# A change to a kernel

A Trainium2 kernel in raw Bass. Each change is traced through the code before it is run; then its result is given, and at the end why.

## The inputs

From the reference program:

~~~python
D_MODEL = 1024
BATCH = 1
SEQ = 512
DEPTH = 2
DEC_BATCH = 8
DEC_SEQ = 1
PAST_LEN = 4096
PAGE_SIZE = 128
N_A_LAYERS = DEPTH // 2
N_B_LAYERS = DEPTH - N_A_LAYERS
N_DENSE = (DEPTH + 1) // 2
N_MOE = DEPTH // 2
DN_HEADS = 6
DN_DK = 128
DN_DV = 128
DN_QK_DIM = DN_HEADS * DN_DK
DN_V_DIM = DN_HEADS * DN_DV
CONV_W = 4
CONV_DIM = 2 * DN_QK_DIM + DN_V_DIM
CHUNK = 64
MLA_HEADS = 6
Q_LORA = 384
KV_LORA = 256
QK_NOPE = 128
QK_ROPE = 64
V_HEAD = 128
ROPE_THETA = 10000.0
Q_BLOCK = 128
MLA_SCALE = (QK_NOPE + QK_ROPE) ** -0.5
N_MEM = 256
MEM_HEADS = 4
MEM_HD = 64
MEM_DIM = MEM_HEADS * MEM_HD
MIX_WIDTH = DN_V_DIM + MEM_DIM
IN_A = CONV_DIM + DN_V_DIM + 2 * DN_HEADS + MEM_DIM
IN_B = Q_LORA + MEM_DIM
D_FF = 2816
N_EXPERTS = 8
TOP_K = 2
D_FF_E = 1408
EPS = 1e-6
kernel_name = "yoco_gdn_mla_memory_decoder_step"
F32 = jnp.float32
~~~

The reference program's inputs, by name, type and shape:

~~~text
x_prompt: float32 [1, 512, 1024]
x_sample: float32 [8, 1, 1024]
cache_mem_k: float32 [2, 8, 256, 4, 64]
cache_mem_v: float32 [2, 8, 256, 4, 64]
cache_ckv: float32 [320, 128, 256]
cache_kpe: float32 [320, 128, 64]
state_delta: float32 [1, 8, 6, 128, 128]
state_conv: float32 [1, 8, 3, 2304]
page_table: int32 [8, 32]
mem_prompt: float32 [1, 256, 1024]
g_mix: float32 [2, 1024]
g_ffn: float32 [2, 1024]
g_final: float32 [1024]
w_in_a: float32 [1, 1024, 3340]
conv_w: float32 [1, 4, 2304]
a_log: float32 [1, 6]
dt_bias: float32 [1, 6]
g_onorm: float32 [1, 128]
w_in_b: float32 [1, 1024, 640]
g_qlora: float32 [1, 384]
w_q_b: float32 [1, 384, 1152]
g_kv: float32 [1024]
w_kv_a: float32 [1024, 320]
g_ckv: float32 [256]
w_uk: float32 [256, 6, 128]
w_uv: float32 [256, 6, 128]
g_mem: float32 [2, 1024]
w_mem_kv: float32 [2, 1024, 512]
w_out: float32 [2, 1024, 1024]
w_gate: float32 [1, 1024, 2816]
w_up: float32 [1, 1024, 2816]
w_down: float32 [1, 2816, 1024]
w_router: float32 [1, 1024, 8]
we_gate: float32 [1, 8, 1024, 1408]
we_up: float32 [1, 8, 1024, 1408]
we_down: float32 [1, 8, 1408, 1024]
~~~

## The kernel

This version passes the check below. Parts that the changes do not touch are left out, as marked.

~~~python
from contextlib import ExitStack
import concourse.bass as bass
from concourse import mybir
F32 = mybir.dt.float32
F32R = mybir.dt.float32r
U8 = mybir.dt.uint8
I32 = mybir.dt.int32
ALU = mybir.AluOpType
ACT = mybir.ActivationFunctionType
X = mybir.AxisListType.X
P = 128
D = 1024
KT = D // P
S = 512
NB = 8
T = S + NB
HALF = T // 2
HALVES = [(0, HALF), (HALF, T)]
NT = S // P
H = 6
HD = 128
CW = 4
QKV = 3 * H
CONV = QKV * HD
IN_A = CONV + H * HD + 2 * H + 256
MEM = 256
# ... lines 27 to 29 left out
KV = 256
ROPE = 64
QH = HD + ROPE
QHP = KV + ROPE
# ... lines 34 to 37 left out
PAGES = 32
GP = 8
NG = PAGES // GP
GROUPS = NB * NG
PSLOTS = 8
CHUNKS = GROUPS // 2
# ... lines 44 to 50 left out
GC = GP * QB
WS = 11
DS = 4
DENSE_WS = 8
GU_HIGH, D_HIGH = WS - DENSE_WS, 2
DENSE_USES = [len(range(s, 2 * FB, DENSE_WS)) for s in range(WS)]
# ... lines 57 to 65 stand in the diff
EX_LOADS = 2 * EX_PAIRS + 1
EX_AHEAD = 4
# ... lines 68 to 77 left out
LENGTH_AT = [4, 6, 8, 10, 12, 14, 16] + [QKV + i for i in range(2 * H - 7)]
# ... lines 79 to 90 left out
def build(nc, a, o):
    (y_prompt, y_sample, p_delta, p_conv, p_ckv, p_kpe, p_mem_k, p_mem_v, s_delta, s_conv, s_ckv, s_kpe) = o
    with ExitStack() as ctx:
# ... lines 94 to 100 left out
        def rounded(name, shape, over, at=0):
            return nc.alloc_sbuf_tensor_at(name, [P] + list(shape), F32R, offset=base[over] + at)[:]
# ... lines 103 to 106 left out
        hT = fixed("hT", [P, KT, T])
# ... lines 108 to 183 left out
        arena_bytes = 102960
        arena = fixed("arena", [P, arena_bytes // 4])
        def place(at, *shape):
            n = 1
            for s in shape:
                n *= s
            assert at % 4 == 0 and at + 4 * n <= arena_bytes, (at, shape)
            v = arena[:, at // 4:at // 4 + n]
            if len(shape) == 2:
                v = v.rearrange("p (a b) -> p a b", a=shape[0])
            if len(shape) == 3:
                v = v.rearrange("p (a b c) -> p a b c", a=shape[0], b=shape[1])
            return v, at + 4 * n
        xtok, q = place(0, 5, D)
        gtok, q = place(q, D)
        cvtok, q = place(q, CONV)
        mtok, q = place(q, 2, D)
# ... lines 201 to 207 stand in the diff
        gdn0 = q
        U, q = place(q, 2, UW + 1)
# ... lines 210 to 218 left out
        cout, _ = place(q, 2, 512)
        EG, q = place(q, S)
        DT, q = place(q, S)
        t1, _ = place(q, S)
# ... lines 223 to 233 stand in the diff
        d_ring, q = place(D_RING, DS, FB * P)
        def placed(name, q, *shape):
            _, end = place(q, *shape)
            return rounded(name, shape, "arena", q), end
        actH, q = placed("actH", 0, FB, T)
        actL, q = placed("actL", q, FB, T)
        hH, q = placed("hH", q, KT, T)
        hL = rounded("hL", [KT, T], "hT")
        d_high, q = placed("d_high", q, D_HIGH, FB * P)
        sg, q = place(q, 2, T)
        down_sum, q = place(q, 2, HALF)
        assert q <= D_RING
        square0, _ = place(0, KT, T)
        stream0, _ = place(FB * T * 4, KT, T)
        square1, _ = place(2 * FB * T * 4, KT, T)
# ... lines 249 to 253 left out
        back, _ = place(q, 10, D)
        htok, _ = place(q, 5, D)
# ... lines 256 to 277 left out
        after_mq1 = q
# ... lines 279 to 283 left out
        assert q - after_mq1 >= 4 * (TSLOTS - 1) * GP * QHP
# ... lines 285 to 288 left out
        mla0 = q
# ... lines 290 to 293 left out
        sq1, q = place(q, 3, T)
        rot, q = place(q, T)
# ... lines 296 to 302 stand in the diff
        Pa, q = place(q, NT, S)
        PTa, q = place(q, NT, S)
        page_slots, after_pages = place(mla0, PSLOTS - NG, GP * QHP)
        q = after_pages
        turned_last, after_pages = place(q, GP * QHP)
# ... lines 308 to 315 stand in the diff
        ring_slots = w_ring.rearrange("p s k c -> p (s k c)")[:, 0:NG * GP * QHP].rearrange("p (s c) -> p s c", s=NG)
        EARLY = NG // 2
        keys1 = w_ring.rearrange("p s k c -> p (s k c)")[:, EARLY * GP * QHP:EARLY * GP * QHP + NB * 2 * MEM].rearrange("p (n t c) -> p n t c", n=NB, t=2)
        assert EARLY * GP * QHP + NB * 2 * MEM <= NG * GP * QHP
        Wq = w_ring.rearrange("p s k c -> p (s k c)")[:, NG * GP * QHP:NG * GP * QHP + 2 * (CB + RB) * QB].rearrange("p (s c) -> p s c", s=2)
        assert NG * GP * QHP + 2 * (CB + RB) * QB <= WS * KT * P
# ... lines 322 to 325 left out
        def mem_space(at):
            Pm, q = place(at, 2, NT, MEM)
# ... lines 328 to 342 left out
        w_loaded = [sem(f"w_loaded{i}") for i in range(WS)]
        w_used = [sem(f"w_used{i}") for i in range(WS)]
# ... lines 345 to 361 left out
        h_ready = sem("h_ready")
# ... lines 363 to 377 left out
        samp_ready = sem("samp_ready")
# ... lines 379 to 382 left out
        on_done = sem("on_done")
# ... lines 384 to 393 left out
        sd_out = sem("sd_out")
# ... lines 395 to 423 left out
        h_high = sem("h_high")
        h_split = sem("h_split")
# ... lines 426 to 442 left out
        groups_used = sem("groups_used")
# ... lines 444 to 465 left out
        w_turn = [0]
        w_order = []
        loops = {}
        split_at = []
        loops["split_skip"] = 0
        top_user = {}
# ... lines 472 to 487 left out
        def filled(eng, key):
            b, _, s, v = result[key]
            eng.wait_ge(s, v)
            return bank[b]
        def bank_of(key):
            return bank[result[key][0]]
        def freed(eng, key):
            b, n, _, _ = result[key]
            eng.wait_ge(bank_free[b], n + 1)
        def weights_block(pe, key, rhs, spans, before=None):
            s = w_turn[0] % WS
            w_turn[0] += 1
            n = w_uses[s]
            w_uses[s] += 1
            w_order.append((key, s, n))
            pe.wait_ge(w_loaded[s], 16 * (n + 1))
            out = [claim(pe, (key, i), (w_used[s], n + 1)) for i in range(len(spans))]
            for kt in range(KT):
                if before is not None:
                    before(kt)
                for i, (lo, hi) in enumerate(spans):
                    mm = pe.matmul(out[i][:, 0:hi - lo], w_ring[:, s, kt, :], rhs[:, kt, lo:hi],
                                   start=(kt == 0), stop=(kt == KT - 1))
            mm.then_inc(w_used[s], 1)
        def split_parts(n):
            s, _, t, _ = split_at[n]
# ... lines 514 to 545 left out
        def expert_loaded(eng, p, m):
            w0, d0, _ = loops["ex_loads"]
            if m < 2 * FB:
                j, _ = gu_load(m)
# ... lines 550 to 556 left out
        def expert_done(eng, p, m, back=0):
            eng.wait_ge(high_free, p * BLOCKS + (EX_HIGH + m + 1 - back * BLOCKS))
        block = ctx.enter_context(nc.Block())
        @block.tensor
        def _(pe):
# ... lines 562 to 569 left out
            def split_block(key, s, t, x_high, x_low, ready=None, late_ready=None):
                n, u = len(split_at), w_uses[s]
                w_uses[s] += 1
                w_order.append((key, s, u))
                split_at.append((s, u, t, top_user.get(t)))
                top_user[t] = s, u
                low, top = w_low[:, s], w_low[:, t]
                pe.wait_ge(split, n + 1 + loops["split_skip"])
                outs = [claim(pe, (key, i), (w_used[s], u + 1))[:, 0:HALF] for i in range(2)]
                for kt in range(KT):
                    if ready is not None:
                        ready(kt)
                    highs = [x_high[:, kt, lo:hi] for lo, hi in HALVES]
                    lows = [x_low[:, kt, lo:hi] for lo, hi in HALVES]
                    if late_ready is None:
                        mm = product(outs, low[:, kt, :], top[:, kt, :], lows, highs, kt == 0, kt == KT - 1)
                    else:
                        for out, x in zip(outs, highs):
                            pe.matmul(out, top[:, kt, :], x, start=(kt == 0), stop=False)
                        for out, x in zip(outs, highs):
                            pe.matmul(out, low[:, kt, :], x, start=False, stop=False)
                if late_ready is not None:
                    for kt in range(KT):
                        late_ready(kt)
                        for out, (lo, hi) in zip(outs, HALVES):
                            mm = pe.matmul(out, top[:, kt, :], x_low[:, kt, lo:hi], start=False, stop=(kt == KT - 1))
                mm.then_inc(w_used[s], 1)
# ... lines 597 to 689 left out
                                   start=True, stop=True)
                mm.then_inc(full(key), 1)
# ... lines 692 to 698 stand in the diff
                    i = LENGTH_AT.index(blk)
                    pe.wait_ge(l2_sq, i + 1)
# ... lines 701 to 723 left out
            pe.wait_ge(cnew_ready, QKV)
            for g in range(5):
                n = min(4, QKV - 4 * g)
                b = claim(pe, ("cn", g))
                for j in range(n):
# ... lines 729 to 737 stand in the diff
            b = claim(pe, "skt")
            for h in range(H):
# ... lines 740 to 744 left out
            def sample_reads(h):
                s = loops["state_slots"][h]
                b = claim(pe, "sk", pinned=7) if h == 0 else bank[7]
                pe.wait_ge(decayed, h + 1)
                for n in range(NB):
# ... lines 750 to 752 left out
                    if n == NB - 2:
                        mm.then_inc(w_used[s], 1)
# ... lines 755 to 961 left out
            def dense_mixer(name, parts):
# ... lines 963 to 967 left out
                for e in range(parts):
                    for k in range(2 * FB):
                        s = k % DENSE_WS
                        _, low, top = block_parts(k)
                        pe.wait_ge(split, SPLIT_DENSE + e * BLOCKS + k + 1)
# ... lines 973 to 975 left out
                        for kt in range(KT):
                            if e == 0 and k == 0:
                                pe.wait_ge(h_split, PARTS_DENSE + kt + 1)
# ... lines 979 to 985 left out
                        mm.then_inc(w_used[s], 1)
                    pe.wait_ge(act_split, e * 2 * FB + 2 * FB + 1)
                    for i in range(KT):
                        _, low, top = block_parts(2 * FB + i)
                        pe.wait_ge(split, SPLIT_DENSE + e * BLOCKS + 2 * FB + i + 1)
# ... lines 991 to 1032 left out
            mem_sample_turn(0)
            mem_out_rows(0, 1)
# ... lines 1035 to 1051 stand in the diff
            while w_turn[0] % WS:
                w_turn[0] += 1
            dense_mixer("dense", DENSE_PARTS)
            def kv_stream(kt):
                pe.wait_ge(h_ready, 2 * KT + kt + 1)
# ... lines 1057 to 1066 left out
            for blk in range(5):
                weights_block(pe, ("b", blk), stream1, HALVES, (lambda kt: pe.wait_ge(h_ready, 3 * KT + kt + 1)) if blk == 0 else None)
# ... lines 1069 to 1127 left out
            for h in range(H):
# ... lines 1129 to 1141 left out
                mm.then_inc(full(("ao", h)), 1)
# ... lines 1143 to 1196 left out
            for c in range(CHUNKS + 2):
# ... lines 1198 to 1217 left out
                if 1 <= c <= CHUNKS:
                    v = c - 1
                    pv = claim(pe, ("pv", v), (groups_used, 2 * v + 2), pinned=6 + v % 2)
                    for i in range(2 * GP):
                        values, _ = page_slot(2 * v + i // GP)
                        t, g = i % GP, i % 4
                        if t == 0:
                            pe.wait_ge(pexpT_ready, 2 * v + i // GP + 1)
                        mm = pe.matmul(pv[g * QB:(g + 1) * QB, 0:KV], pexpT[:, v % 2, i * QB:(i + 1) * QB],
                                       values[:, t * KV:(t + 1) * KV], start=(i < 4), stop=(i >= 2 * GP - 4))
                        if t == GP - 1:
                            mm.then_inc(groups_used, 1)
            lanes[0] = 8
            pe.wait_ge(olat_ready, NB)
            b = claim(pe, "ov")
            for h in range(H):
                for ct in range(2):
# ... lines 1235 to 1241 stand in the diff
            turn[0] = 0
            for hf in range(2):
# ... lines 1244 to 1247 left out
            def lane_parts(kt0):
                square_pair(NORM_FFN1, square2, kt0, 3 * KT + 5)
# ... lines 1250 to 1257 stand in the diff
            lanes[0] = 8
            turn[0] = 0
# ... lines 1260 to 1311 left out
            with pe.Fori(0, PASSES) as p:
                with pe.If(p < n_passes):
                    for m in range(2 * FB):
# ... lines 1315 to 1317 left out
                        _, low, top = expert_parts(m)
                        pe.wait_ge(split, p * BLOCKS + split0 + m + 1)
# ... lines 1320 to 1335 left out
                    for i in range(KT):
                        bk = 4 + i % 2
                        j, half = divmod(i, 2)
                        _, low, top = expert_parts(2 * FB + i)
                        pe.wait_ge(split, p * BLOCKS + split0 + 2 * FB + i + 1)
# ... lines 1341 to 1350 left out
        def _(dve):
# ... lines 1352 to 1356 left out
            def weights_low(n, skip=0):
                raw_block, low, top = split_parts(n)
                dve.wait_ge(high, skip + n + 1)
                dve.tensor_tensor(low, raw_block, top.bitcast(F32), ALU.subtract).then_inc(split, 1)
            def stream_low(low, src, top, nth):
                dve.wait_ge(h_high, nth + 1)
                dve.tensor_tensor(low, src, top.bitcast(F32), ALU.subtract).then_inc(h_split, 1)
            def norm(i, g, nth, new=True):
# ... lines 1365 to 1367 left out
                for kt in range(KT):
                    dve.scalar_tensor_tensor(out=hT[:, kt, :], in0=xT[:, kt, :], scalar=gains[:, kt, GAIN[g]:GAIN[g] + 1],
                                             in1=rstd, op0=ALU.mult, op1=ALU.mult).then_inc(h_ready, 1)
# ... lines 1371 to 1377 left out
            for l in range(2):
                for kt in range(KT):
                    b = filled(dve, ("memT", kt // 2))
                    dve.tensor_scalar(mnT[:, l, kt, :], b[:, (kt % 2) * MEM:(kt % 2 + 1) * MEM],
# ... lines 1382 to 1386 left out
            dve.tensor_copy(convw.rearrange("p a b -> p (a b)"), b[:, 0:QKV * 28]).then_inc(free("convw"), 1)
            for kt in range(KT):
                b = filled(dve, ("xT", kt))
                dve.tensor_copy(xT[:, kt, 0:S], b).then_inc(free(("xT", kt)), 1)
            b = filled(dve, "xTs")
# ... lines 1392 to 1398 stand in the diff
            link(dve.tensor_scalar(page_f, page_f, float(P // GP), run, ALU.mult, ALU.add))
            dve.tensor_copy(page_rows, page_f).then_inc(page_rows_ready, 1)
# ... lines 1401 to 1434 left out
            for blk in range(QKV):
# ... lines 1436 to 1441 left out
                for j in range(CW):
# ... lines 1443 to 1445 left out
                    else:
# ... lines 1447 to 1452 stand in the diff
                    gate_values()
# ... lines 1454 to 1457 left out
                if blk - 2 in LENGTH_AT:
                    unit_length(LENGTH_AT.index(blk - 2))
# ... lines 1460 to 1465 stand in the diff
            dve.tensor_reduce(mask8, ident.rearrange("p (g k) -> p k g", k=QB)[:, QB - NB:QB, :], X, ALU.add)
# ... lines 1467 to 1480 left out
            for grp in range(2):
# ... lines 1482 to 1530 left out
                for c in range(NT):
                    cc = slice(c * P, (c + 1) * P)
                    for i, h in enumerate(heads):
                        b = filled(dve, ("o", h, c))
                        dve.tensor_copy(hT[:, h, cc], b[:, 0:P]).then_inc(free(("o", h, c)), 1)
# ... lines 1536 to 1547 left out
                if grp == 0:
# ... lines 1549 to 1554 left out
                    dve.tensor_tensor(hT[:, 0:H, S:T], sa, read[:, :, :, 0], ALU.add).then_inc(free("sk"), 1)
# ... lines 1556 to 1572 left out
            def mem_keys(l, n):
                _, _, Kb, prod, _ = mem_bufs[l]
# ... lines 1575 to 1591 left out
            def mem_sample_out(l):
# ... lines 1593 to 1601 left out
                dve.engine_nop().then_inc(samp_ready, 1)
# ... lines 1603 to 1622 left out
            def head_norm(h):
                for hf, (lo, hi) in enumerate(HALVES):
                    key = ("onr", h, hf)
                    b = filled(dve, key)
                    dve.tensor_tensor(hT[:, h, lo:hi], hT[:, h, lo:hi], b[:, 0:HALF], ALU.mult).then_inc(free(key), 1)
                freed(dve, ("onr", h, 1))
                freed(dve, ("onr", h, 0))
                dve.engine_nop().then_inc(on_done, 1)
            def to_stream(dst, kt, g):
                dve.tensor_scalar(dst[:, kt, :], xT[:, kt, :], gains[:, kt, GAIN[g]:GAIN[g] + 1], None, ALU.mult).then_inc(h_ready, 1)
            def low_stream(kt):
                dve.wait_ge(h_high, PARTS_DENSE + kt + 1)
                dve.tensor_tensor(hL[:, kt, :], stream0[:, kt, :], hH[:, kt, :].bitcast(F32), ALU.subtract).then_inc(h_split, 1)
# ... lines 1636 to 1639 left out
            def low_part(n):
                raw_block, low, top = block_parts(n % BLOCKS)
                dve.wait_ge(high, SPLIT_DENSE + n + 1)
                dve.tensor_tensor(low, raw_block, top.bitcast(F32), ALU.subtract).then_inc(split, 1)
# ... lines 1644 to 1703 left out
            head_norm(3)
            mem_maxima(0, 3)
# ... lines 1706 to 1718 stand in the diff
                for hf in range(2):
                    add_to_stream((("o", 0, blk), hf), blk, hf)
# ... lines 1721 to 1730 stand in the diff
            freed(dve, ("ssq", NORM_KV, 1))
            link(dve.reciprocal(rstd, rstd))
# ... lines 1733 to 1819 left out
            def turn_rope(G):
# ... lines 1821 to 1823 left out
                _, kpe = page_slot(G)
                dve.transpose(turned[G % TSLOTS][:, GP * KV:GP * QHP], kpe)
            def turn_part(G, part):
                at = slice(part * GP * KV // 2, (part + 1) * GP * KV // 2)
                ckv, _ = page_slot(G)
# ... lines 1829 to 1835 left out
            for c in range(CHUNKS + 2):
# ... lines 1837 to 1885 left out
                if c >= 3 and c % 2:
# ... lines 1887 to 1896 left out
                    freed(dve, ("pvT", done))
                    for ct in range(2):
# ... lines 1899 to 1915 stand in the diff
                freed(dve, (("o", 1, blk), 1))
                to_stream(stream2, blk, NORM_FFN1)
            def over(v):
                return v.unsqueeze(2).to_broadcast([P, 5, NE])
            dve.memset(rtok, 1.0).then_inc(h_ready, 1)
# ... lines 1921 to 1923 left out
            dve.reciprocal(rtok, rtok).then_inc(h_ready, 1)
            dve.wait_ge(h_ready, 5 * KT + 2)
# ... lines 1926 to 1976 left out
            f0, _, _ = loops["experts"]
            split0 = SPLIT_EX
            per = EXPERT_USES
            for g in range(4):
                dve.wait_ge(h_high, PARTS_EX + g + 1)
# ... lines 1982 to 1993 left out
            with dve.Fori(0, PASSES) as p:
                with dve.If(p < n_passes):
                    def low_part(m):
                        raw_block, low, top = expert_parts(m)
                        dve.wait_ge(high, p * BLOCKS + split0 + m + 1)
                        dve.tensor_tensor(low, raw_block, top.bitcast(F32), ALU.subtract).then_inc(split, 1)
# ... lines 2000 to 2017 left out
                    for g in range(4):
                        dve.wait_ge(h_high, p * 4 + PARTS_EX + 4 + g + 1)
# ... lines 2020 to 2048 left out
        def _(act):
# ... lines 2050 to 2057 left out
            def weights_high(n):
                s, u, _, before = split_at[n]
                raw_block, _, top = split_parts(n)
                act.wait_ge(w_loaded[s], 16 * (u + 1))
                if before is not None:
                    act.wait_ge(w_used[before[0]], before[1] + 1)
                act.activation(top, raw_block, ACT.Copy).then_inc(high, 1)
            def stream_high(top, src):
                act.activation(top, src, ACT.Copy).then_inc(h_high, 1)
            def squares(ready):
                for kt in range(KT):
                    ready(kt)
                    act.activation(hT[:, kt, :], xT[:, kt, :], ACT.Square).then_inc(sq_done, 1)
# ... lines 2071 to 2086 left out
            act.activation(memss, memss, ACT.Sqrt, bias=epst[:, 0:1], scale=1.0 / D).then_inc(mem_sq, 1)
            freed(act, "xTs")
            squares(lambda kt: None)
            for l in range(2):
# ... lines 2091 to 2094 left out
                for t in range(2):
                    b = filled(act, ("mtok", l, t))
                    act.activation(mkt[:, l, t, :], b[:, 0:MEM], ACT.Copy)
# ... lines 2098 to 2104 stand in the diff
                y = Y[:, blk % 2, :]
                act.activation(qkv[:, blk, 0:S], y[:, 0:S], ACT.Silu).then_inc(qkv_ready, 1)
                act.activation(qkv[:, blk, S:T], y[:, S + 3::CW], ACT.Silu).then_inc(qkv_ready, 1)
            def l2_root(blk):
# ... lines 2109 to 2111 left out
                for hf, (lo, hi) in enumerate(HALVES):
                    b = filled(act, ("l2", blk, hf))
                    act.activation(nr0[:, blk % 2, lo:hi], b[:, 0:HALF], ACT.Sqrt, bias=epst[:, 1:2] if q else epst[:, 0:1],
# ... lines 2115 to 2120 stand in the diff
                        act.wait_ge(conv_y, CW * (blk - 1))
                        act.wait_ge(cnew_ready, blk - 1)
# ... lines 2123 to 2126 left out
                elif blk < QKV + H:
                    for hf, (lo, hi) in enumerate(HALVES):
                        copy(keys[hf], zs[:, blk - QKV, lo:hi], func=ACT.Silu)
                else:
                    for hf, (lo, hi) in enumerate(HALVES):
                        copy(keys[hf], mq0[:, blk - QKV - H, lo:hi])
# ... lines 2133 to 2164 left out
            act.wait_ge(conv_y, CW * QKV)
            act.wait_ge(cnew_ready, QKV)
            act.wait_ge(qkv_ready, 2 * QKV)
            def decay(h):
                s = loops["state_slots"][h]
                act.wait_ge(w_loaded[s], 16 * (loops["ring_before"][s] + 1))
# ... lines 2171 to 2174 left out
            def mask_keys(part):
                s = loops["mask_slots"][part]
                act.wait_ge(w_used[s], loops["ring_before"][s])
# ... lines 2178 to 2240 left out
            def mem_queries(l):
                b = filled(act, ("mqs", l))
                act.activation(mqst[0:NB, :], b[0:NB, 0:MEM], ACT.Copy).then_inc(free(("mqs", l)), 1)
# ... lines 2244 to 2263 left out
            def high_part(n):
                f0, w0, d0 = loops["dense"]
                e, m = divmod(n, BLOCKS)
                raw_block, _, top = block_parts(m)
                if m < 2 * FB:
                    s = m % DENSE_WS
                    act.wait_ge(w_loaded[s], e * 16 * DENSE_USES[s] + 16 * (w0[s] + m // DENSE_WS + 1))
                else:
                    i = m - 2 * FB
                    act.wait_ge(d_loaded[i % DS], e * 32 + 16 * (d0[i % DS] + i // DS))
                last, back = last_in(GU_HIGH if m < 2 * FB else D_HIGH, m)
                block_used(act, e, last, back)
                if n < GU_HIGH:
                    s = DENSE_WS + (n + 1) % GU_HIGH
                    act.wait_ge(w_used[s], w0[s])
                act.activation(top, raw_block, ACT.Copy).then_inc(high, 1)
# ... lines 2280 to 2296 left out
            def square_of(dst, kt, nth):
                act.wait_ge(h_ready, nth + kt + 1)
                act.activation(dst[:, kt, :], xT[:, kt, :], ACT.Square).then_inc(sq_done, 1)
            freed(act, ("ds", H - 1, NT - 1))
            for h in range(H):
                act.activation(sqb[:, h, :], hT[:, h, :], ACT.Square).then_inc(on_sq, 1)
# ... lines 2303 to 2309 left out
            mem_turned(0, 0)
            mem_exps(0, 2)
# ... lines 2312 to 2331 stand in the diff
            freed(act, (("ckv", 1), 1))
            for j in range(2):
# ... lines 2334 to 2364 left out
            for c in range(CHUNKS):
# ... lines 2366 to 2381 left out
                for half in range(2):
                    for a in range(QUAD):
                        src = pturn[half * QB:(half + 1) * QB, c % 2, :].rearrange("k (t a h) -> k t a h", t=GP, a=QUAD)[:, :, a, :]
# ... lines 2385 to 2408 stand in the diff
            for hf, (lo, hi) in enumerate(HALVES):
                copy((("part", NORM_FFN1), hf), rstd2[:, lo:hi])
            parts("rt_part")
            act.wait_ge(h_ready, 5 * KT + 1)
            b = filled(act, "rt")
            act.activation(rtok[:, 0:NT], b[:, SS_AT:SS_AT + 2 * NT:2], ACT.Sqrt, bias=epst[:, 0:1], scale=1.0 / (QB * D))
            act.activation(rtok[0:NB, NT:NT + 1], b[0:NB, SS_AT + 2 * NT:SS_AT + 2 * NT + 1], ACT.Sqrt, bias=epst[0:NB, 0:1],
                           scale=1.0 / (QB * D)).then_inc(sq_done, 1)
# ... lines 2417 to 2419 left out
            act.wait_ge(h_ready, 5 * KT + 2)
# ... lines 2421 to 2427 left out
            for g in range(4):
                b = filled(act, ("hx", g))
                act.activation(ehH[:, 2 * g:2 * g + 2, :], b[:, 0:2 * SLOTS].rearrange("p (a b) -> p a b", a=2), ACT.Copy).then_inc(h_high, 1)
# ... lines 2431 to 2439 left out
            with act.Fori(0, PASSES) as p:
                with act.If(p < n_passes):
                    def high_part(m):
                        raw_block, _, top = expert_parts(m)
                        expert_loaded(act, p, m)
                        act.wait_ge(high_free, p * BLOCKS + m + 1)
                        act.activation(top, raw_block, ACT.Copy).then_inc(high, 1)
# ... lines 2447 to 2461 left out
                    for g in range(4):
                        act.wait_ge(hx, p * 4 + 4 + g + 1)
                        act.activation(ehH[:, 2 * g:2 * g + 2, :], bank[6 + g % 2][:, 0:2 * SLOTS].rearrange("p (a b) -> p a b", a=2),
                                       ACT.Copy).then_inc(h_high, 1)
# ... lines 2466 to 2482 left out
        def _(pool):
# ... lines 2484 to 2497 left out
            for l in range(2):
                for t in range(2):
                    freed(pool, ("mtok", l, t))
                    pool.dma_start(mem_out_k[l, t], mkt[:, l, t, :]).then_inc(mem_out, 16)
# ... lines 2502 to 2521 left out
            for g in range(5):
                n = min(4, QKV - 4 * g) * P
                cols = slice(g * 512, g * 512 + n)
                freed(pool, ("cn", g))
                pool.dma_start(p_conv[0, 0, :, cols], cout[0:3, g % 2, 0:n]).then_inc(co_out[g % 2], 16)
                pool.dma_start(s_conv[0, :, CW - 2, cols], cout[3:11, g % 2, 0:n]).then_inc(co_out[g % 2], 16)
# ... lines 2528 to 2592 left out
            for s in range(WS):
                if loops["projected"][s]:
                    pool.wait_ge(w_used[s], loops["projected"][s])
# ... lines 2596 to 2607 left out
            for G in range(PSLOTS, GROUPS):
                if G % NG == 0:
                    query_weights(G // NG)
                pool.wait_ge(groups_used, G - PSLOTS + 1)
# ... lines 2612 to 2634 left out
            with pool.Fori(0, PASSES) as p:
                with pool.If(p < n_passes):
                    pool.wait_ge(hx, p * 4 + 4)
                    pool.dma_start(hrow[0:ROWS], pass_rows(p + 1)).then_inc(hrow_in, 16)
                    pool.wait_ge(high_free, p * BLOCKS + EX_HIGH)
# ... lines 2640 to 2664 left out
            pool.wait_ge(sd_out, 16 * H)
# ... lines 2666 to 2668 left out
        def _(sp):
            def load(dst, src, signal):
                sp.dma_start(dst, src).then_inc(signal, 16)
# ... lines 2672 to 2687 left out
            def weights(keys):
                for key in keys:
                    at, s, n = w_order.pop(0)
                    assert at == key
                    if n:
                        sp.wait_ge(w_used[s], n)
# ... lines 2694 to 2705 left out
                    elif kind == "ckv":
                        w = rows(a["w_kv_a"])[:, :, KV:KV + ROPE]
                        sp.dma_start(dst[:, :, 0:ROPE], w).then_inc(tables_in, 16)
                        sp.wait_ge(tables_in, 16)
# ... lines 2710 to 2720 left out
            sp.dma_start(g_ck, a["g_ckv"].rearrange("(k p) -> p k", p=P),
# ... lines 2722 to 2725 left out
            for j in range(GP):
                sp.dma_start(page_rows[j * P // GP:(j + 1) * P // GP, :],
                             a["page_table"].rearrange("n (g j) -> j (n g)", j=GP)[j].partition_broadcast(P // GP),
                             allow_slow_non_contiguous=True).then_inc(table_in, 16)
            weights([("a", i) for i in range(QKV + H + 2)])
# ... lines 2731 to 2737 stand in the diff
                ck = a["cache_mem_k"][l].rearrange("n (t p) h d -> n p t (h d)", p=P)
                for n in range(NB):
                    if n >= 2:
                        sp.wait_ge(kb_in[n % 2], 16 * (NB // 2 * l + n // 2))
# ... lines 2742 to 2747 left out
            def dense_mixer(name, parts, wg, wu, wd):
                f0, w0, d0 = loops[name]
                with sp.Fori(0, parts) as e:
                    for k in range(2 * FB):
                        s = k % DENSE_WS
                        sp.wait_ge(w_used[s], e * DENSE_USES[s] + w0[s] + k // DENSE_WS)
                        load(w_ring[:, s, :, :], (wu if k % 2 else wg)(e, k // 2), w_loaded[s])
                    for i in range(KT):
                        s, r = i % DS, i // DS
                        sp.wait_ge(d_used[s], e * 2 + d0[s] + r)
                        load(d_ring[:, s, :].rearrange("p (f c) -> p f c", f=FB), wd(e, i), d_loaded[s])
            freed(sp, ("ds", H - 1, NT - 1))
            sp.wait_ge(pd_out, 16 * H)
# ... lines 2761 to 2764 left out
            sp.wait_ge(sd_out, 16 * H)
# ... lines 2766 to 2772 left out
            sp.wait_ge(d_used[DS - 1], loops["dense"][2][DS - 1] + 2 * DENSE_PARTS)
# ... lines 2774 to 2781 left out
            for s in range(WS):
                if loops["projected"][s]:
                    sp.wait_ge(w_used[s], loops["projected"][s])
# ... lines 2785 to 2788 left out
            for i in range(KT):
                k = ((i + 1) * KT * P - 1) // (GP * QHP)
                sp.wait_ge(groups_used, max(G for G in range(GROUPS) if G % PSLOTS == k) + 1)
                weights([("o", 1, i)])
            filled(sp, "ov")
            sp.wait_ge(rows_out, 16 * ZFILL)
            sp.wait_ge(ck_out, 16 * 10)
            load(gfin, a["g_final"].partition_broadcast(P), tables_in)
            w0, d0, _ = loops["ex_loads"]
            sp.wait_ge(spread, 160)
            for s in range(WS):
                sp.wait_ge(w_used[s], w0[s])
            sp.wait_ge(routed, 4)
            n_passes = sp.value_load(table[0:1, PASSES:PASSES + 1], min_val=1, max_val=PASSES)
            with sp.Fori(0, PASSES) as p:
                with sp.If(p < n_passes):
# ... lines 2805 to 2807 left out
                    for j in range(EX_LOADS):
                        s, r = j % EX_SLOTS, j // EX_SLOTS
                        sp.wait_ge(w_used[s], p * EX_USES[s] + w0[s] + r)
                        dst, _ = gu_slots[s]
# ... lines 2812 to 2817 left out
                    for s in range(EX_DOWN):
                        sp.wait_ge(d_used[s], p + d0[s])
                        load(down_slots[s][0], columns("we_down", s * 2 * P, (s + 1) * 2 * P), d_loaded[s])
            for t in range(NT + 1):
                sp.wait_ge(normed, t + 1)
# ... lines 2823 to 2826 left out
            sp.wait_ge(y_done, 16 * 5)
# ... lines 2828 to 2879 left out
~~~

## The check

Each version is built for the chip and then run in the instruction-level simulator with its race detector on. The run must end, and the outputs must be finite and agree with the reference within bounds. A version can fail by a data race, a semaphore race, a deadlock, NaN or inf, wrong values, a read of memory that it has not written, or a refusal by the build. The simulator fills memory that was never written with NaN and refuses most reads of bytes that still belong to an earlier tile.

## Change 1, to the kernel above

~~~diff
--- before.py
+++ after.py
@@ -57,9 +57,10 @@
 DENSE_USES[DENSE_WS:] = [0] * GU_HIGH
 BLOCKS = 2 * FB + KT
 SPLIT_AHEAD = 2
-SPLIT_DENSE, PARTS_DENSE = 0, 0
-SPLIT_O1, PARTS_O1 = 60, 8
-SPLIT_EX, PARTS_EX = 68, 17
+SPLIT_A, PARTS_A = 0, 0
+SPLIT_O0, PARTS_O0 = 26, 8
+SPLIT_DENSE, PARTS_DENSE = 34, 16
+SPLIT_EX, PARTS_EX = 94, 24
 EXPERT_USES = [6, 5, 6, 5, 4, 4, 6, 6]
 EX_SLOTS, EX_DOWN, EX_HIGH, EX_OUT = 5, 4, 5, 4
 EX_PAIRS = FB // 2
@@ -201,7 +202,7 @@
         mnT, q = place(q, 2, KT, MEM)
         mscr, q = place(q, D)
         kvT, q = place(q, 2, 4, MEM)
-        mkt, q = place(q, 2, 2, MEM)
+        mkt, mkt_end = place(q, 2, 2, MEM)
         qkv, q = place(0, QKV, T)
         zs, q = place(q, H, T)
         mq0, q = place(q, 2, T)
@@ -223,11 +224,16 @@
         kbg, q = place(q, S)
         vn, q = place(q, 3, P)
         St, q = place(q, 3, P)
+        lmask_at = q
         lmw, q = place(q, 2 * LEVELS * P // 4)
         lmask = lmw.bitcast(U8).rearrange("p (l j) -> p l j", l=2 * LEVELS)
         sqb, q = place(gdn0, H, T)
         nrow, q = place(q, T)
-        Vb0, _ = place(q, NB, 2, MEM)
+        Vb0, vb0_end = place(q, NB, 2, MEM)
+        assert mkt_end + KT * T * 4 <= lmask_at
+        hH0 = rounded("hH0", [KT, T], "arena", mkt_end)
+        oH0 = rounded("oH0", [KT, T], "arena", vb0_end)
+        assert vb0_end + KT * T * 4 <= arena_bytes
         ktok = hT[:, KT - 1, 0:2 * P].rearrange("p (a c) -> p a c", a=2)
         vtok2 = Pm32.rearrange("p (a c) -> p a c", a=2)
         D_RING = arena_bytes // 32 * 32 - DS * FB * P * 4
@@ -296,7 +302,7 @@
         qlr, q = place(q, 3, T)
         rstd2, _ = place(q, T)
         stream1, _ = place(10400, KT, T)
-        square2, _ = place(mla0 + KT * T * 4, KT, T)
+        square2, _ = place(0, KT, T)
         stream2, _ = place(mla0, KT, T)
         knT, q = place(mla0, H, S)
         vtok, q = place(q, NT, H * P)
@@ -308,8 +314,6 @@
         turned3, _ = place(after_mq1, TSLOTS - 1, GP * QHP)
         turned = [turned3[:, k, :] for k in range(TSLOTS - 1)] + [turned_last]
         fourfold, _ = place(0, 4, 4 * QB)
-        oH1, q1 = placed("oH1", 5 * D * 4 - KT * T * 4, KT, T)
-        assert q1 <= after_mq1 + 2 * GP * QHP * 4
         wkT, q = place(q, H, 2 * P)
         wq8, q = place(after_pages, (CB + RB) * NB * H)
         zrow, q = place(q, ZCOLS)
@@ -692,7 +696,10 @@
             pe.wait_ge(lanes_ready, 2)
             lane_sums("ba_part", wba_lanes, hT, lambda kt: pe.wait_ge(h_ready, kt + 1))
             for blk in range(QKV + H + 2):
-                weights_block(pe, ("a", blk), hT, HALVES)
+                if blk == 0:
+                    split_block(("a", blk), 0, DENSE_WS, hH0, hL, lambda kt: pe.wait_ge(h_high, kt + 1), lambda kt: pe.wait_ge(h_split, kt + 1))
+                else:
+                    split_block(("a", blk), blk % DENSE_WS, DENSE_WS + blk % GU_HIGH, hH0, hL)
                 if blk == 0:
                     token_rows("ba", "ba_part", SEL)
                 if blk in LENGTH_AT:
@@ -729,9 +736,9 @@
                     mm = pe.transpose(b[0:11, j * P:(j + 1) * P], cnew[:, 4 * g + j, :], ident)
                 mm.then_inc(full(("cn", g)), 1)
             pe.wait_ge(l2_done, 2 * H)
-            t0 = w_turn[0]
-            loops["mask_slots"] = [(t0 + 3 + i) % WS for i in range(2)]
-            loops["state_slots"] = [(t0 + 5 + h) % WS for h in range(H)]
+            w_turn[0] = 1
+            loops["mask_slots"] = [4, 5]
+            loops["state_slots"] = [6, 7, 8, 9, 10, 0]
             loops["ring_before"] = list(w_uses)
             for s in loops["state_slots"]:
                 w_uses[s] += 1
@@ -1035,17 +1042,14 @@
             mem_sample_back(0)
             mem_sample_out(0)
             def mixed(kt):
-                if kt < H:
-                    pe.wait_ge(on_done, kt + 1)
-                else:
-                    freed(pe, ("mo", 0, 1))
-                    pe.wait_ge(samp_ready, 1)
+                pe.wait_ge(h_split, PARTS_O0 + kt + 1)
+            top_user.clear()
             lanes[0] = 6
             turn[0] = 2
             for hf in range(2):
                 claim(pe, (("part", NORM_FFN0), hf), pinned=6 + hf)
             for blk in range(KT):
-                weights_block(pe, ("o", 0, blk), hT, HALVES, mixed if blk == 0 else None)
+                split_block(("o", 0, blk), 1 + blk, 9 + blk % 2, oH0, hL, mixed if blk == 0 else None)
                 if blk in (3, 5, 7):
                     square_pair(NORM_FFN0, square0, blk - 3, KT)
             lanes[0] = 8
@@ -1235,7 +1239,10 @@
                     mm = pe.matmul(b[:, h * NB:(h + 1) * NB], wuv[:, ct, h * P:(h + 1) * P], olat[:, ct, h * NB:(h + 1) * NB],
                                    start=(ct == 0), stop=(ct == 1))
             mm.then_inc(full("ov"), 1)
-            top_user.clear()
+            freed(pe, "ov")
+            freed(pe, ("ao", H - 1))
+            freed(pe, ("mo", 1, 1))
+            pe.wait_ge(samp_ready, 2)
             while w_turn[0] % WS:
                 w_turn[0] += 1
             lanes[0] = 4
@@ -1250,8 +1257,7 @@
                 pe.wait_ge(h_ready, 4 * KT + kt0 + 2)
                 lane_pair("rt_part", wrt_lanes, stream2, kt0)
             for blk in range(KT):
-                split_block(("o", 1, blk), blk, DENSE_WS + blk % 2, oH1, hL,
-                            (lambda kt: pe.wait_ge(h_split, PARTS_O1 + (KT + 1))) if blk == 0 else None)
+                weights_block(pe, ("o", 1, blk), hT, HALVES)
                 if blk in (3, 5, 7):
                     lane_parts(blk - 3)
             lane_parts(KT - 2)
@@ -1392,7 +1398,14 @@
             dve.tensor_copy(xT[:, :, S:T], b[:, 0:KT * NB].rearrange("p (k n) -> p k n", k=KT)).then_inc(free("xTs"), 1)
             freed(dve, "xTs")
             freed(dve, "convw")
+            weights_low(0)
+            weights_low(1)
             norm(NORM_MIX0, NORM_MIX0, 1)
+            for hf in range(2):
+                filled(dve, ("ba_part", hf))
+            for kt in range(KT):
+                stream_low(hL[:, kt, :], hT[:, kt, :], hH0[:, kt, :], kt)
+            weights_low(2)
             dve.wait_ge(table_in, 16 * GP)
             dve.tensor_copy(page_f, page_rows).then_inc(page_rows_ready, 1)
             dve.wait_ge(page_rows_ready, 1)
@@ -1447,6 +1460,7 @@
                         dve.wait_ge(conv_y, CW * blk + j)
                         dve.scalar_tensor_tensor(out=y, in0=u[:, j:j + CONVW], scalar=tap, in1=y, op0=ALU.mult,
                                                  op1=ALU.add).then_inc(conv_y, 1)
+                weights_low(blk + GU_HIGH)
                 if blk == 0:
                     gate_inputs()
                 if blk == 1:
@@ -1460,6 +1474,8 @@
             for blk in range(2 * H):
                 if LENGTH_AT[blk] + 2 >= QKV:
                     unit_length(blk)
+                    if LENGTH_AT[blk] + GU_HIGH + 3 < QKV + H + 2:
+                        weights_low(LENGTH_AT[blk] + GU_HIGH + 3)
             dve.wait_ge(l2_done, 2 * H)
             dve.wait_ge(act_split, 1)
             dve.tensor_scalar(later, incl, -1.0, -NEG, ALU.add, ALU.mult)
@@ -1706,13 +1722,21 @@
             mem_norm(0, 2)
             for n in range(6, NB):
                 mem_keys(0, n)
+            weights_low(26)
             head_norm(4)
             head_norm(5)
             mem_norm(0, 3)
+            for h in range(4):
+                stream_low(hL[:, h, :], hT[:, h, :], oH0[:, h, :], PARTS_O0 + h)
             mem_sample_max(0)
             mem_sample_norm(0)
+            weights_low(26 + 1)
             mem_sample_out(0)
+            for h in range(4, KT):
+                stream_low(hL[:, h, :], hT[:, h, :], oH0[:, h, :], PARTS_O0 + h)
             for blk in range(KT):
+                if blk + 2 < KT:
+                    weights_low(26 + blk + 2)
                 if blk == KT - 1:
                     filled(dve, (("o", 0, blk), 1))
                     low_stream(0)
@@ -1721,10 +1745,11 @@
                 freed(dve, (("o", 0, blk), 0))
                 freed(dve, (("o", 0, blk), 1))
                 to_stream(stream0, blk, NORM_FFN0)
-                if KT - 3 <= blk < KT - 1:
-                    low_part(blk - (KT - 3))
+                if blk == KT - 2:
+                    low_part(0)
             for kt in range(1, KT):
                 low_stream(kt)
+            low_part(1)
             dense_mixer("dense", DENSE_PARTS)
             for kt in range(KT):
                 to_stream(stream1, kt, NORM_MIX1)
@@ -1899,17 +1924,9 @@
                         ins = dve.tensor_tensor(olat[:, ct, done:H * NB:NB], otmp[:, ct, :], tot, ALU.mult)
                     ins.then_inc(olat_ready, 1)
                     dve.wait_ge(olat_ready, done + 1)
-                if c == CHUNKS - 1:
-                    for kt in range(KT):
-                        cols = slice(0, S if kt < H else T)
-                        stream_low(hL[:, kt, cols], hT[:, kt, cols], oH1[:, kt, cols], PARTS_O1 + kt)
             b = filled(dve, "ov")
             dve.tensor_copy(hT[:, 0:H, S:T], b[:, 0:H * NB].rearrange("p (h n) -> p h n", h=H)).then_inc(free("ov"), 1)
-            weights_low(0, 2 * BLOCKS)
-            stream_low(hL[:, 0:H, S:T], hT[:, 0:H, S:T], oH1[:, 0:H, S:T], PARTS_O1 + KT)
             for blk in range(KT):
-                if blk + 1 < KT:
-                    weights_low(0 + blk + 1, 2 * BLOCKS)
                 for hf in range(2):
                     add_to_stream((("o", 1, blk), hf), blk, hf)
                 freed(dve, (("o", 1, blk), 0))
@@ -2098,7 +2115,12 @@
                     act.activation(memv[:, l, t, :], b[:, MEM:2 * MEM], ACT.Copy).then_inc(free(("mtok", l, t)), 1)
                 if l == 0:
                     rms(NORM_MIX0, QB * D)
-            act.wait_ge(h_ready, KT)
+                    weights_high(0)
+                    weights_high(1)
+            for kt in range(KT):
+                act.wait_ge(h_ready, kt + 1)
+                stream_high(hH0[:, kt, :], hT[:, kt, :])
+            weights_high(2)
             parts("ba_part")
             def silu(blk):
                 act.wait_ge(conv_y, CW * (blk + 1))
@@ -2115,6 +2137,8 @@
                                    scale=float(HD) if q else 1.0).then_inc(free(("l2", blk, hf)), 1)
             for blk in range(QKV + H + 2):
                 keys = [(("a", blk), hf) for hf in range(2)]
+                if blk + GU_HIGH < QKV + H + 2:
+                    weights_high(blk + GU_HIGH)
                 if blk < QKV:
                     u = U[:, blk % 2, :]
                     if blk >= 2:
@@ -2312,20 +2336,33 @@
             mem_turned(0, 1)
             mem_out_rows(0, 0)
             mem_exps(0, 3)
+            act.wait_ge(sd_out, 16 * H)
+            weights_high(26)
+            weights_high(26 + 1)
             mem_turned(0, 2)
+            for h in range(4):
+                act.wait_ge(on_done, h + 1)
+                stream_high(oH0[:, h, :], hT[:, h, :])
             mem_turned(0, 3)
             mem_sample_exp(0)
             mem_out_rows(0, 1)
             mem_sample_back(0)
-            act.wait_ge(sd_out, 16 * H)
+            for kt in range(4, KT):
+                if kt < H:
+                    act.wait_ge(on_done, kt + 1)
+                else:
+                    act.wait_ge(samp_ready, 1)
+                stream_high(oH0[:, kt, :], hT[:, kt, :])
             for kt in range(KT):
+                if kt + 2 < KT:
+                    weights_high(26 + kt + 2)
                 freed(act, (("o", 0, kt), 0))
                 freed(act, (("o", 0, kt), 1))
                 act.activation(square0[:, kt, :], xT[:, kt, :], ACT.Square).then_inc(sq_done, 1)
                 act.wait_ge(h_ready, KT + kt + 1)
                 act.activation(hH[:, kt, :], stream0[:, kt, :], ACT.Copy).then_inc(h_high, 1)
-                if KT - 3 <= kt < KT - 1:
-                    high_part(kt - (KT - 3))
+                if kt >= KT - 2:
+                    high_part(kt - (KT - 2))
             parts(("part", NORM_FFN0))
             dense_mixer("dense", DENSE_PARTS)
             stream_rms(NORM_KV)
@@ -2385,24 +2422,12 @@
                         dst = pexpT[a * QB:(a + 1) * QB, c % 2, half * GC:(half + 1) * GC].rearrange("k (t j) -> k t j", t=GP)[:, :, 0:HS]
                         ins = act.activation(dst, src, ACT.Copy)
                     ins.then_inc(pexpT_ready, 1)
-                if c == CHUNKS - 2:
-                    for kt in range(KT):
-                        if kt == H:
-                            act.wait_ge(samp_ready, 2)
-                        stream_high(oH1[:, kt, 0:S] if kt < H else oH1[:, kt, :], hT[:, kt, 0:S] if kt < H else hT[:, kt, :])
                 if c % 2:
                     act.wait_ge(pexp_ready, n + 1)
                     if n >= 2:
                         filled(act, ("pvT", n - 2))
                     copy(("pv", c - 1), pvs2[n % 2], scale=corr[:, n % 2:n % 2 + 1])
-            act.wait_ge(groups_used, GROUPS - NG)
-            weights_high(0)
-            weights_high(0 + 1)
-            freed(act, "ov")
-            stream_high(oH1[:, 0:H, S:T], hT[:, 0:H, S:T])
             for kt in range(KT):
-                if kt + 2 < KT:
-                    weights_high(0 + kt + 2)
                 freed(act, (("o", 1, kt), 0))
                 freed(act, (("o", 1, kt), 1))
                 act.activation(square2[:, kt, :], xT[:, kt, :], ACT.Square).then_inc(sq_done, 1)
@@ -2731,7 +2756,10 @@
             weights([("o", 0, i) for i in range(3)])
             for h in range(H):
                 s = loops["state_slots"][h]
-                sp.wait_ge(w_used[s], loops["ring_before"][s])
+                if s < DENSE_WS:
+                    sp.wait_ge(w_used[s], loops["ring_before"][s])
+                else:
+                    filled(sp, (("a", QKV + H + 1), 1))
                 load(state_of(h).rearrange("p (n v) -> p n v", n=NB), a["state_delta"][0, :, h].rearrange("n k v -> k n v"), w_loaded[s])
             def memory_keys(l):
                 Kb = mem_bufs[l][2]
~~~

### Trace

**Step 1, the hunks.**
- Constants: A gets split products 0..25, O0 26..33, dense from 34, experts from 94; stream parts 0, 8, 16, 24.
- Arena: `mkt_end`, `lmask_at`, `vb0_end`; new F32R tiles `hH0`, `oH0`; `square2` moves to 0; `oH1` goes.
- PE: the 26 `("a", blk)` blocks become `split_block` (raw slot blk % 8, top slot 8 + blk % 3); `w_turn[0] = 1`; fixed mask and state slots; O0 is split (raw 1 + blk, top 9 + blk % 2); O1 returns to `weights_block`, with four waits before it.
- DVE: `weights_low` and `stream_low` for A and O0, `low_part(0)` and `low_part(1)` moved, the O1 ones removed.
- ACT: `weights_high` and `stream_high` for A and O0, `sd_out` wait earlier, `high_part` at kt 6 and 7, the O1 ones removed.
- SP: state loads into slots of 8 and up wait for `("a", 25)`.

**Step 2, constants.** `WS` 11 and `DENSE_WS` 8 give `GU_HIGH` = 3. FB = D_FF_E / 128 = 11, so BLOCKS = 22 + 8 = 30. Two dense parts make 60: 26 + 8 = 34 and 34 + 60 = 94 agree. Streams: 8 + 8 = 16, and 8 for dense gives 24. The old 68 and 17 were 60 + 8 and 8 + 9, so the counting scheme is the same.

**Step 3, space.** `mkt_end`: 20480 + 4096 + 9216 + 8192 + 16384 + 4096 + 8192 + 4096 = 74752. `hH0` takes 16640 bytes, ending at 91392. Whether `lmask_at` reaches that depends on lines 210 to 218, left out. `gdn0` = 37440 + 12480 + 4160 = 54080; `vb0_end` = 54080 + 12480 + 2080 + 16384 = 85024; `oH0` ends at 101664, under 102960 by 1296 bytes. That assert holds.

**Step 4, `oH0` against `d_ring`.** `D_RING` = 102944 − 22528 = 80416, so they overlap. Can an SP load land while PE still reads `oH0`? The `d_ring` loads follow the 22 gate/up loads on SP, and load k = 8 waits for a use of slot 0 by a dense block. Matmuls complete in program order by the Trainium skill's TensorE page, so O0 is over by then. No conflict.

**Step 5, `hL` over `hT`.** `hL` has the bytes of `hT`, so `stream_low` overwrites its source. The readers are ACT, closed by `dve.wait_ge(h_high, nth + 1)`, and the `ba_part` lane sums, closed by `filled(dve, ("ba_part", hf))` for both halves. PE block 0 waits for `h_split`. Ordered.

**Step 6, ring slots after A.** Slot 0 last holds block 24, slot 1 block 25, slots 4 and 5 blocks 20 and 21, slots 6 and 7 blocks 22 and 23. `ring_before` covers those. Slots 8 to 10 have no raw uses, and `filled(sp, (("a", QKV + H + 1), 1))` covers their reads as tops. O0 tops 9 and 10 were state slots; ACT's `sd_out` wait stands before `weights_high(26)`. Dense tops 9 and 10 at kt 6 and 7 follow the frees of O0 blocks 6 and 7, their last users. These places fit.

**Step 7, `high` on ACT during A.** 0, 1 and 2 come before the loop. The loop issues `weights_high(blk + GU_HIGH)` while blk + 3 < 26, so blk 0..22 give 3..25. Total 26. `weights_high(3)` waits through `top_user[8]` for block 0, which needs split 1 and the streams, all issued before. Its start can proceed.

**Step 8, `split` on DVE during A.** Is there one `weights_low` for every n in 0..25? Before the convolution loop: 0, 1, 2, a count of 3. In `for blk in range(QKV)`, `weights_low(blk + GU_HIGH)` gives 3 at the first trip, 12 at blk 9, 20 at blk 17. Count 21. Five remain: 21, 22, 23, 24, 25.

They must come from the tail:
`if LENGTH_AT[blk] + 2 >= QKV:` then `if LENGTH_AT[blk] + GU_HIGH + 3 < QKV + H + 2: weights_low(LENGTH_AT[blk] + GU_HIGH + 3)`.
`LENGTH_AT` is [4, 6, 8, 10, 12, 14, 16, 18, 19, 20, 21, 22]; the printed line gives seven even entries and QKV + 0..4. By hand:
- index 6: 16 + 2 = 18, enters; 16 + 6 = 22 < 26, `weights_low(22)`.
- index 7: 18 + 6 = 24, `weights_low(24)`.
- index 8: 19 + 6 = 25, `weights_low(25)`.
- index 9: 20 + 6 = 26, not below 26; indices 10 and 11 likewise give none.

So 21 and 23 are never made. `split` reaches 3 + 18 + 3 = 24 in A, while block 25 needs 26. The jump from 16 to 18 in the list drops 23, and an offset of 6 at 16 starts at 22.

**Step 9, following PE.** Block n waits `pe.wait_ge(split, n + 1 + loops["split_skip"])`, with split_skip set to 0 at the top.
- Block 20 needs 21: met by the convolution loop.
- Block 21 needs 22: met by `weights_low(22)` once `high` is 23, which ACT gives at blk 19 after block 19. Block 21 then multiplies slot 5 as its low part although it still holds the raw weights, so its values are wrong.
- Block 22 needs 23: `weights_low(24)` waits for high 25, made at ACT blk 21 after block 21. Met.
- Block 23 needs 24: `weights_low(25)` waits for high 26, made at ACT blk 22 after block 22. Met, again with raw weights as low part.
- Block 24 needs 25: no increment is left in A.

**Step 10, can a later increment free block 24?** The next `weights_low` on DVE is 26, after the grp loops, whose `filled(dve, ("o", h, c))` needs PE products issued behind block 24. It also needs high 27, made by ACT after its block loop, where ACT must first get the results of blocks 24 and 25. PE waits on DVE, and DVE and ACT wait on PE. No other printed line increments `split` before then; the unprinted lines of the old version cannot hold such calls, since its total of 60 + 8 is fully used.

**Step 11, does a race come first?** Block 21's read of slot 5 follows split 22, which follows high 23, which follows ACT's wait for that load on the same queue. Block 23 follows high 26 likewise. Both reads are ordered and of written bytes, so the race detector has nothing there.

**Step 12, the rest.** O1 now waits for `ov`, `ao`, `mo` and `samp_ready` 2 before reading `hT`, which covers the printed writers of that operand. `square2` at 0 covers 16640 bytes below `mla0`; its other tenants stand partly in left-out lines.

**Step 13, weighing.** The wrong low parts of blocks 21 and 23 would spoil values, but the run cannot reach a comparison. Block 24's wait for `split` ≥ 25 against a reachable 24 holds on every schedule. The forecast is a deadlock in the mixer-A projections; the one unseen matter before it is the `lmask_at` assert.

Verdict before the run: it deadlocks (chance of passing: 3 in 100).

### Result

The version read memory that it had not written, or went out of bounds.

~~~text
RuntimeError: Attempt to read data for sbuf tensor w_low_57 (id: 40) accessed memory that's potentially conflicting with
  - w_ring (line 96, 
~~~

## Trying a fix

Step 8 found this fault: low parts 21 and 23 are never made. Block 21 has raw slot 21 % 8 = 5, so its `w_low` read meets bytes last written as `w_ring`, the two names in the message. The text is cut after line 96 and gives no slot.

~~~diff
--- before.py
+++ after.py
@@ -1472,9 +1472,11 @@
                 if blk - 2 in LENGTH_AT:
                     unit_length(LENGTH_AT.index(blk - 2))
+            next_low = QKV + GU_HIGH
             for blk in range(2 * H):
                 if LENGTH_AT[blk] + 2 >= QKV:
+                    while next_low < min(LENGTH_AT[blk] + GU_HIGH + 3, QKV + H + 2):
+                        weights_low(next_low)
+                        next_low += 1
                     unit_length(blk)
-                    if LENGTH_AT[blk] + GU_HIGH + 3 < QKV + H + 2:
-                        weights_low(LENGTH_AT[blk] + GU_HIGH + 3)
             dve.wait_ge(l2_done, 2 * H)
             dve.wait_ge(act_split, 1)
~~~

The tail now gives 21 before index 6, 22 and 23 before index 7, 24 before index 8 and 25 before index 9, so A reaches 26 splits in order. This keeps the convolution loop's lead of LENGTH_AT + 5 over `unit_length`. The new risk is a circular wait through the left-out lines of `l2_root`, although `nr0` has two buffers. Faults later in the run, in O0, O1 or the moved `square2`, may have been hidden. A pass is more likely than not. Chance of passing: 66 in 100.

The patched version passed the check.

The run confirms that the version passes with all 26 low parts made, and that the feared circular wait does not arise; the patched version was not run on a chip. The patch cures the fault and gives up nothing of the change. It places parts 21 to 25 before the `unit_length` calls of indices 6 to 9, so those calls come behind them on DVE.

## Why change 1 failed

The deciding rule is the check's own: most reads, this one among them, are refused when their bytes still belong to another tile. A wait on `split` is met by any increments that reach the count, so it cannot show which slot was rewritten. Before the change these blocks used `weights_block`, which reads the raw slot under its own name after `w_loaded` and needs no low part.

By the code a chip would be harmed too (not run): block 21 would use raw weights as its low part, and block 24 would wait for 25 with `split` at 24.

The trace in hindsight. Steps 8 and 9 reached the cause. Step 11 then closed the matter with "ordered and of written bytes, so the race detector has nothing there". It tested only for a race and for unwritten memory, and left out the check's third rule on reads, that of bytes belonging to an earlier tile.

Step 13 therefore ranked wrongly, and its clause that the `lmask_at` assert is the one unseen matter before the hang is false: the refused read stood before it as well. It weighed wrong values against the hang and took the hang as first, though block 21 is issued before block 24. Asking under which name the bytes of slot 5 were last written would have shown the refusal before the run.

The recounted sums of steps 2, 3 and 8 hold. The stall at block 24 is the same fault's later effect, which no run reached. The patched version does not have it, since its five tail calls bring the count to 26. The passing run also settles the `lmask_at` assert that step 13 left open.

To carry over. When a producer's calls are indexed through a list while consumers wait only on a count, write out the indices and match each to its consumer. At the first missing one, ask which tile last wrote the bytes that the consumer reads before following the count to a later stall.
